# A change to a kernel

A Trainium2 kernel in raw Bass. Each change is traced through the code before it is run; then its result is given, and at the end why.

## The inputs

From the reference program:

~~~python
D_MODEL = 1024
BATCH = 1
SEQ = 1024
DEPTH = 1
DEC_BATCH = 8
DEC_SEQ = 8
PAST_LEN = 1024
PAGE_SIZE = 128
SB_HEADS = 8
SB_HEAD_DIM = 64
SB_WIDTH = SB_HEADS * SB_HEAD_DIM
Q_BLOCK = 128
SB_BIAS_INIT = -6.0
SSM_INNER = D_MODEL
SSM_HEAD_DIM = 64
SSM_HEADS = SSM_INNER // SSM_HEAD_DIM
SSM_GROUPS = 2
SSM_STATE = 128
CONV_WIDTH = 4
SSM_CHUNK = 128
CONV_DIM = SSM_INNER + 2 * SSM_GROUPS * SSM_STATE
PEER_HEADS = 8
PEER_KEYS = 128
PEER_EXPERTS = PEER_KEYS * PEER_KEYS
PEER_KEY_DIM = 256
PEER_TOPK = 16
PEER_TOKEN_BLOCK = 128
EPS = 1e-6
IN_SPLIT_SIZES = (SB_WIDTH, SB_WIDTH, SB_WIDTH, SSM_INNER, CONV_DIM, SSM_HEADS, D_MODEL, D_MODEL)
IN_PROJ_COLS = 3 * SB_WIDTH + SSM_INNER + CONV_DIM + SSM_HEADS + 2 * D_MODEL
kernel_name = 'hybrid_stickbreak_ssd_peer_decode_step'
~~~

The reference program's inputs, by name, type and shape:

~~~text
x_prompt: float32 [1, 1024, 1024]
x_sample: float32 [8, 8, 1024]
cache_k: float32 [1, 80, 128, 8, 64]
cache_v: float32 [1, 80, 128, 8, 64]
state_conv: float32 [1, 8, 3, 1536]
state_ssm: float32 [1, 8, 16, 64, 128]
page_table: int32 [8, 8]
c_prompt: float32 [1, 1024]
c_sample: float32 [8, 1024]
norm1_w: float32 [1, 1024]
norm2_w: float32 [1, 1024]
w_ada: float32 [1, 1024, 6144]
b_ada: float32 [1, 6144]
w_in: float32 [1, 1024, 6160]
sb_bias: float32 [1, 8]
conv_w: float32 [1, 4, 1536]
conv_b: float32 [1, 1536]
dt_bias: float32 [1, 16]
a_log: float32 [1, 16]
d_skip: float32 [1, 16]
ssm_norm_w: float32 [1, 1024]
w_br_attn: float32 [1, 512, 1024]
w_br_ssm: float32 [1, 1024, 1024]
w_out: float32 [1, 1024, 1024]
peer_w_query: float32 [1, 1024, 2048]
peer_keys1: float32 [1, 128, 128]
peer_keys2: float32 [1, 128, 128]
peer_u: float32 [1, 16384, 1024]
peer_v: float32 [1, 16384, 1024]
norm_f_w: float32 [1024]
~~~

## The kernel

This version passes the check below. Parts that the changes do not touch are left out, as marked.

~~~python
from contextlib import ExitStack, contextmanager
import numpy as np
import concourse.bass as bass
from concourse import mybir
ALU = mybir.AluOpType
ACT = mybir.ActivationFunctionType
AX = mybir.AxisListType
F32 = mybir.dt.float32
F16 = mybir.dt.float16
I32 = mybir.dt.int32
U32 = mybir.dt.uint32
P = 128
D = 1024
KC = D // P
SEQ = 1024
NSEQ = 8
LS = 8
TS = NSEQ * LS
# ... lines 19 to 21 left out
HEADS, HD = 8, 64
AW = HEADS * HD
SH, SP_ = 16, 64
NG, NST = 2, 128
CW = 4
CONV = D + 2 * NG * NST
# ... lines 28 to 34 left out
EH, TOPK, NK = 8, 16, 128
GRP = 4
NGRP = NK // GRP
TB = 32
TD = (TILES - 1) * P - TS
NTB = TD // TB
DSPLITS = ((0, TD // 2), (TD // 2, TD // 2))
ND = len(DSPLITS)
FULL = EH * TOPK
BLOCKS = 2
NROWS = BLOCKS * FULL
# ... lines 46 to 60 left out
MOD_FIRST = 2 * KC
# ... lines 62 to 70 left out
    def __init__(self, eng, sem, passed=None):
        self.eng, self.sem, self.passed, self.base, self.n = eng, sem, passed, 0, 0
# ... lines 73 to 90 left out
def constants():
# ... lines 92 to 102 left out
    same = r // LS == q // LS
    c[:TS, C_BTRI:C_BTRI + TS] = same & (r <= q)
    c[:TS, C_BSTRICT:C_BSTRICT + TS] = same & (r < q)
    c[:TS, C_SEQ:C_SEQ + NSEQ] = r // LS == np.arange(NSEQ)[None, :]
    p = np.arange(P)
    c[:, C_PAIR:C_PAIR + TS] = p[:, None] % TS == np.arange(TS)[None, :]
    odd = p // LS % 2
    c[:, C_SIDE], c[:, C_SIDE + 1] = 1 - odd, odd
    return c
def build(nc, a):
    with ExitStack() as top:
        taken = []
        def sem(name):
            taken.append(nc.alloc_semaphore(name=name))
            return taken[-1]
        def keep(name, shape, dt=F32):
            return top.enter_context(nc.sbuf_tensor(name, shape, dt))
# ... lines 120 to 132 left out
        a["u_rows"] = nc.dram_tensor("tmp_u_rows", (NK, P, D), F32, kind="Internal").ap()
        with nc.sbuf_tensor("dt_tok", [P, TILES + 1, SH], F32) as s["dt_tok"]:
            with nc.sbuf_tensor("q", [HD, 2, SEQ], F32) as s["q"], nc.sbuf_tensor("k", [HD, 2, SEQ], F32) as s["k"], \
                    nc.sbuf_tensor("v_tok", [P, TILES + 1, AW], F32) as s["v_tok"]:
                with nc.sbuf_tensor("in_ring", [P, RING, KC, P], F32) as s["w_in"]:
                    s["w_in_loaded"] = [sem(f"w_in{u}") for u in range(RING)]
                    with nc.sbuf_tensor("x", [P, KC, T], F32) as s["x"]:
# ... lines 140 to 145 left out
            with nc.sbuf_tensor("y", [P, KC, T], F32) as s["y"]:
                ssd_phase(nc, a, s, sem)
                with nc.sbuf_tensor("x_again", [P, KC, T], F32) as s["x"]:
# ... lines 149 to 155 left out
        with nc.sbuf_tensor("u_chunks", [P, 4, KC, P], F32) as s["u"], \
                nc.sbuf_tensor("u_parts", [P, 2, 4, KC, P], F16) as s["u16"], \
                nc.sbuf_tensor("score_space", [P, 2 * 2 * EH * NK], F32) as s["scores"], \
                nc.sbuf_tensor("onehot_space", [P, 7 * SUB * NK], F16) as s["onehots"], \
                nc.sbuf_tensor("cand_space", [P, 2, EH, NCAND], F32) as s["cands"]:
            s["first"] = first_group(s)
            with nc.sbuf_tensor("h_parts", [P, 2, KC, T], F16) as s["h16"], \
                    nc.sbuf_tensor("row_top", [P, BLOCKS, 2 * EH, TOPK], F32) as s["row_top"], \
                    nc.sbuf_tensor("row_top_i", [P, BLOCKS, 2 * EH, TOPK], U32) as s["row_top_i"]:
# ... lines 165 to 170 left out
def first_group(s):
    spare = s["cands"][:, :, :, :].rearrange("p c h n -> p (c h n)").bitcast(F16)
    n = GRP * TD
    def v_part(x, j):
        return spare[:, x * D:(x + 1) * D] if j == GRP - 1 else s["u16"][:, x, j, :, :].rearrange("p k e -> p (k e)")
# ... lines 176 to 180 left out
class Norm:
    def __init__(self, nc, sem, name, src, squares, s, psum, chunks=KC, rstd=None, splits=SPLITS):
# ... lines 183 to 197 left out
    def roots(self, act):
        for i, (t0, n) in enumerate(self.splits):
# ... lines 200 to 206 left out
        def add(k, i):
            t0, n = self.splits[i]
            return pe.matmul(self.psum[:, i, 0:n], ones, self.sq[:, k, t0:t0 + n], start=(k == 0),
                             stop=(k == self.chunks - 1))
# ... lines 211 to 219 left out
    def vector(self, dve):
        for i, (t0, n) in enumerate(self.splits):
# ... lines 222 to 225 left out
def modulated(dve, link, s, src, dst, norm_w, shift, scale, scaled, bound=None):
# ... lines 227 to 231 left out
    if bound is not None:
# ... lines 233 to 236 left out
        link.link(dve.tensor_scalar(bound[:, 0:1], bound[:, 0:1], D ** 0.5 * (1 + 2.0 ** -10), None, ALU.mult))
        link.link(dve.tensor_tensor(bound[:, 0:1], bound[:, 0:1], bound[:, 1:2], ALU.max))
        link.mark(dve.tensor_scalar(bound[:, 0:1], bound[:, 0:1], 2.0, None, ALU.mult))
    def per_seq(t):
        return t[:, :, 1:].unsqueeze(3).to_broadcast([P, KC, NSEQ, LS])
# ... lines 242 to 244 left out
    own = dst[:, :, SEQ:T].rearrange("p k (s l) -> p k s l", l=LS)
# ... lines 246 to 253 left out
    def __init__(self, nc, ctx, sem, name, tops, ring, spare=()):
        self.tops, self.ring = tops, ring
# ... lines 256 to 270 left out
    def vector(self, dve, turn, per, k, first=0):
# ... lines 272 to 276 left out
class Turned:
    FILLS = 2
    def __init__(self, nc, ctx, sem, name, a, s, sweep, banks):
        self.a, self.s, self.sweep, self.banks = a, s, sweep, banks
        self.rows = ctx.enter_context(nc.sbuf_tensor(name + "_rows", [P, 2, D], F32))
# ... lines 282 to 288 left out
        at = k * self.FILLS + fill
# ... lines 290 to 298 left out
    def scalar(self, act, turn, per, k, fill, first=0):
        at, slot = k * self.FILLS + fill, k % 2
        if fill == 0:
            act.wait_ge(self.stored[slot], turn * (16 * per // 2) + 16 * (k // 2 + 1))
        act.wait_ge(self.turned, turn * (per * self.FILLS) + at + 1)
        act.copy(self.rows[:, slot, fill * 512:(fill + 1) * 512],
                 self.banks[at % len(self.banks)]).then_inc(self.taken, 1)
        if fill == self.FILLS - 1:
# ... lines 307 to 310 left out
            act.dma_start(to, self.rows[:, slot, :]).then_inc(self.stored[slot], 16)
# ... lines 312 to 318 left out
class Scales:
    ROWS, N = 32, 3
# ... lines 321 to 358 left out
def product(pe, bank, left, right, first, last):
    for x, parts in ((0, (0, 1)), (1, (0,))):
        for q, (t0, n) in enumerate(SPLITS):
# ... lines 362 to 369 left out
def ada_phase(nc, a, s, sem):
    N = 1 + NSEQ
    GROUP = 4
    GROUPS = MOD_FIRST // GROUP
    with ExitStack() as ctx:
        ring = ctx.enter_context(nc.sbuf_tensor("ada_ring", [P, MOD_FIRST, KC, P], F32))
        cond = ctx.enter_context(nc.sbuf_tensor("cond", [P, KC, N], F32))
        rows = ctx.enter_context(nc.sbuf_tensor("mod_rows", [N, MOD_FIRST, P], F32))
# ... lines 378 to 389 left out
        with nc.Block() as block:
# ... lines 391 to 412 left out
            def _(pe):
# ... lines 414 to 427 left out
                for c in range(MOD_FIRST):
                    mm = pe.transpose(turn_ps[:, c, :], rows[:, c, :], s["const"][0:N, C_ID:C_ID + N])
                mm.then_inc(mod_turned, 1)
            @block.vector
            def _(dve):
                def copy_rows(g):
                    dve.wait_ge(mod_summed, g + 1)
                    dve.tensor_copy(rows[:, g * GROUP:(g + 1) * GROUP, :].rearrange("q c m -> q (c m)"),
# ... lines 436 to 446 left out
def project_phase(nc, a, s, sem):
    TURNS = NCH // RING
    with ExitStack() as ctx:
        def sb(name, shape):
            return ctx.enter_context(nc.sbuf_tensor(name, shape, F32))
        ring, w_in = s["w_in"], s["w_in_loaded"]
# ... lines 453 to 461 left out
        raw_s = sb("raw_s", [P, NSEQ, CW - 1 + LS])
# ... lines 463 to 491 left out
        with nc.Block() as block:
# ... lines 493 to 502 left out
            def _(sp):
# ... lines 504 to 512 left out
                for u in range(2):
                    rows = slice(u * HD, (u + 1) * HD)
                    sp.dma_start(s["q"][:, u, :], a["proj"][0, rows, 0:SEQ]).then_inc(heads_in, 16)
                    sp.dma_start(s["k"][:, u, :], a["k_out"][0, rows, 0:SEQ]).then_inc(heads_in, 16)
# ... lines 517 to 572 left out
            def _(act):
# ... lines 574 to 589 left out
                def take(i, func, row0, dest, swept, last=False):
                    for u in range(RING):
# ... lines 592 to 601 left out
                        for j, (t0, n) in enumerate(SPLITS):
# ... lines 603 to 621 left out
                with act.Fori(CH_X // RING, CH_G // RING) as i:
                    act.wait_ge(unit_ready, i + 1)
                    for u in range(RING):
                        b = u % 2
                        for j, (t0, n) in enumerate(SPLITS):
# ... lines 627 to 630 left out
                            if own < n:
                                ins = act.activation(raw_s[:, :, CW - 1:], ps[:, b * NS + j, own:n].rearrange(
                                    "p (s l) -> p s l", l=LS), ACT.Copy, scale=unit[:, :])
# ... lines 634 to 652 left out
            def _(dve):
# ... lines 654 to 679 left out
                def convolve(c):
# ... lines 681 to 683 left out
                    cs = conv[:, SEQ:T].rearrange("p (s l) -> p s l", l=LS)
# ... lines 685 to 687 left out
                    at_s = link.mark(dve.tensor_scalar(cs, raw_s[:, :, 0:LS], tap(0), bias,
                                                       ALU.mult, ALU.add))
                    for j in range(1, CW):
# ... lines 691 to 695 left out
                        ins = dve.scalar_tensor_tensor(cs, raw_s[:, :, j:j + LS], tap(j), cs,
# ... lines 697 to 700 left out
                    dve.tensor_copy(out[:, 1:, :], raw_s[:, :, LS:LS + CW - 1]).then_inc(convolved, 1)
# ... lines 702 to 771 left out
def attend_phase(nc, a, s, sem):
    with ExitStack() as ctx:
        def sb(name, shape):
            return ctx.enter_context(nc.sbuf_tensor(name, shape, F32))
# ... lines 776 to 789 left out
        ROWS = 2 * LS
# ... lines 791 to 847 left out
        V_LOAD_AT = {step: k for k, step in enumerate((*range(1, 9), *range(13, 21)))}
        V_SWEEP_AT = {step: k for k, step in enumerate((*range(3, 11), *range(16, 24)))}
# ... lines 850 to 856 left out
        with nc.Block() as block:
            @block.sync
            def _(sp):
# ... lines 860 to 867 left out
                def load(h, u):
                    row = h * HD if isinstance(h, int) else bass.ds(h * HD, HD)
                    rows = slice(row, row + HD) if isinstance(h, int) else row
                    sp.dma_start(q[:, u, :], q_rows[rows, 0:SEQ]).then_inc(qk_in[u], 16)
                    sp.dma_start(k[:, u, :], k_rows[rows, 0:SEQ]).then_inc(qk_in[u], 16)
# ... lines 873 to 929 left out
            def _(pe):
# ... lines 931 to 940 left out
                def past_scores(i, qs):
# ... lines 942 to 946 left out
                    for q in qs:
# ... lines 948 to 953 left out
                        rows = qz[:, i, q * P:(q + 1) * P]
                        keys = kp[:, q, :, :].rearrange("p j k -> p (j k)")
                        for b in range(2):
                            mm = pe.matmul(zp[:, b * 512:(b + 1) * 512], rows, keys[:, b * 512:(b + 1) * 512],
# ... lines 958 to 1065 left out
            def _(dve):
# ... lines 1067 to 1073 left out
                def blocks():
# ... lines 1075 to 1085 left out
                    for g in range(2):
                        rows = slice(g * HD, (g + 1) * HD)
                        for c in range(NC_):
                            ins = dve.tensor_copy(skewed[rows, c, :, g * LS:(g + 1) * LS],
                                                  qd[rows, c, :].rearrange("p (q l) -> p q l", l=LS))
                    ins.then_inc(ready, 1)
                def new_part(n):
# ... lines 1093 to 1105 left out
                    if n == 7:
                        dve.wait_ge(new_act, 3)
                        for g in range(2):
                            ins = dve.tensor_tensor(
                                new_rows.rearrange("p c (q g l) -> p c q g l", g=2, l=LS)[:, :, :, g, :],
                                wn.rearrange("p (c g) (q l) -> p c g q l", g=2, l=LS)[:, :, g, :, :],
                                strict_s[:, 0:NC_, :].rearrange("p h (q l) -> p h q l", l=LS), ALU.mult)
                        ins.then_inc(new_ready, 1)
                def sample(i, u, n):
# ... lines 1115 to 1122 left out
                    if step == at["soften"]:
# ... lines 1124 to 1127 left out
                        dve.tensor_copy(later_s[:, NPAGE - 1, :].rearrange("p (q g l) -> p g q l", g=2, l=LS),
                                        soft_new[:, heads, :].rearrange("p g (q l) -> p g q l", l=LS))
# ... lines 1130 to 1200 left out
            def _(act):
# ... lines 1202 to 1222 left out
                def keep_values(i):
                    act.wait_ge(op_done, i * 2 + 2)
                    for e in range(2):
                        rows = slice(e * HD, e * HD + ROWS)
                        ins = act.copy(o_rows[rows, :, :], op[rows, :].rearrange("p (x d) -> p x d", d=P))
                    ins.then_inc(o_kept, 1)
                def take_past(i):
# ... lines 1230 to 1232 left out
                    for g in range(2):
                        rows = slice(g * HD, (g + 1) * HD)
                        to = o_s[rows, at, :].rearrange("p o (x e l) -> p (o x) e l", e=2, l=LS)
                        ins = act.copy(to, src[rows, :, :, g * LS:(g + 1) * LS])
# ... lines 1237 to 1262 left out
                def head(i, u):
# ... lines 1264 to 1275 left out
                    def weigh(n):
                        _, _, off = STEPS[n]
                        act.wait_ge(weighted, base + n + 1)
                        if n >= 2:
                            act.wait_ge(pv_done, base + n - 1)
                        act.activation(wgt[:, n % 2, off:HALF], zs[:, n % 4, off:HALF], ACT.Exp,
                                       bias=bias).then_inc(w_ready, 1)
                    def take(half, after):
                        act.wait_ge(pv_done, base + after)
                        rows = slice(half * HD, (half + 1) * HD)
                        act.copy(out[rows, u, :], os_[rows, :]).then_inc(o_taken, 1)
                    log(0)
                    act.wait_ge(o_out[u], (i + 1) * 32)
                    for n in range(1, NSTEP):
                        log(n)
                        weigh(n - 1)
# ... lines 1292 to 1296 left out
                    weigh(NSTEP - 1)
# ... lines 1298 to 1307 left out
def ssd_phase(nc, a, s, sem):
    with ExitStack() as ctx:
        def sb(name, shape):
            return ctx.enter_context(nc.sbuf_tensor(name, shape, F32))
        def ps(name, cols):
            return ctx.enter_context(nc.psum_tensor(name, [P, cols], F32))
# ... lines 1314 to 1317 left out
        st = sb("st", [P, D])
# ... lines 1319 to 1322 left out
        xdt_ = sb("xdt", [P, 2, SH, SP_])
        xend_ = sb("xend", [P, 2, SH, SP_])
# ... lines 1325 to 1327 left out
        grow_ = sb("grow", [P, 2, SH, P])
# ... lines 1329 to 1331 left out
        bc_ps, acs_ps = ps("bc_ps", 512), ps("acs_ps", 512)
        st_ps = xt_ps
        PART = SH // 4
        xc_in, zc_in = [sem(f"ssd_x_in{r}") for r in range(3)], [sem(f"ssd_z_in{r}") for r in range(2)]
        dta_done, spread, xt_done, bc_done = sem("dta_done"), sem("spread"), sem("xt_done"), sem("bc_done")
        xdt_ready, cbm_ready, seg_part, st_taken = (
            sem("xdt_ready"), sem("cbm_ready"), sem("seg_part"), sem("state_taken"))
        grown, seg_exp, tail_in, y_done, st_done, taken = (
            sem("grown"), sem("seg_exp"), sem("tail_in"), sem("y_done"), sem("st_done"), sem("ssd_taken"))
# ... lines 1341 to 1352 stand in the diff
        HALF_RING = RING // 2
        mod_ps = acs_ps[0:1 + NSEQ, :]
        mod_rows = s["h"][0:1 + NSEQ, :, :].rearrange("q k t -> q (k t)")[:, 0:(NMOD - MOD_FIRST) * P].rearrange(
            "q (c m) -> q c m", m=P)
        ada_in, mod_summed, mod_kept = sem("ada_rest_in"), sem("mod_rest_summed"), sem("mod_rest_kept")
        mod_turned = sem("mod_rest_turned")
        h1 = sb("h1", [P, 2, D])
        def heads(t, g):
            return t[:, g * PER_G:(g + 1) * PER_G, :]
        with nc.Block() as block:
            @block.sync
            def _(sp):
# ... lines 1365 to 1375 left out
                    sp.dma_start(zc[:, c % 2, :, 0:cols.stop - cols.start], z_rows[:, :, cols]).then_inc(zc_in[c % 2], 16)
                for c in range(2):
                    load_x(c)
                for c in range(TILES + 1):
                    if c < TILES:
                        sp.wait_ge(mod_summed, c + 1)
                        at = c * RING + MOD_FIRST
                        sp.dma_start(ring[:, :, :, :],
                                     a["w_ada"][at:at + RING].rearrange("c p k m -> p c k m")).then_inc(ada_in, 16)
# ... lines 1385 to 1401 stand in the diff
            @block.tensor
            def _(pe):
                def tri(n):
                    return const[0:n, C_TRI:C_TRI + n] if n == P else const[0:n, C_BTRI:C_BTRI + n]
                def transposed(c, n):
                    pe.wait_ge(xc_in[c % 3], 16 * (c // 3 + 1))
                    if c >= 2:
                        pe.wait_ge(st_taken, c - 1)
                    for k in range(KC):
# ... lines 1411 to 1432 left out
                def results(c, heads_):
# ... lines 1434 to 1439 left out
                    for h in heads_:
                        rows, k = (h % 2) * SP_, h // 2
                        out = y_ps[rows:rows + SP_, k * P:(k + 1) * P]
                        pe.matmul(out, xdt_[:, r, h, :], seg_[:, r, h, :], start=True, stop=False)
                        mm = pe.matmul(out, st[:, h * SP_:(h + 1) * SP_], grow_[:, r, h, :], start=False, stop=True)
# ... lines 1445 to 1495 left out
                both(TILES, n)
                pe.matmul(acs_ps[0:n, 0:SH], tri(n), dta[0:n, TILES, :], start=True, stop=True).then_inc(acs_done, 1)
                for k in range(4):
                    spread_out(TILES, n, k)
                xdt, seg, grow, xend, btok = (x[:, 0] for x in (xdt_, seg_, grow_, xend_, btok_))
                pe.wait_ge(tail_in, TILES + 1)
                for h in range(SH):
                    rows, c = (h % 2) * SP_, h // 2
# ... lines 1504 to 1514 stand in the diff
                    pe.wait_ge(own_b, q + 1)
                    if q:
                        pe.wait_ge(s_free, q)
                    for g in range(NG):
                        mm = pe.matmul(st_ps[:, g * 512:(g + 1) * 512], bseq[0:n, q % 2, g, :],
                                       heads(xend, g)[0:n], start=True, stop=True)
                    mm.then_inc(st_done, 1)
            @block.scalar
# ... lines 1523 to 1549 left out
            def _(dve):
# ... lines 1551 to 1559 left out
                for rows, t in ((P, slice(0, TILES)), (TS, slice(TILES, TILES + 1))):
                    dt = s["dt_tok"][0:rows, t, :]
                    link.link(dve.tensor_tensor(dt, dt, dta[0:rows, t, :], ALU.max))
                    w = neg_a[0:rows, :].unsqueeze(1).to_broadcast([rows, t.stop - t.start, SH])
                    link.link(dve.scalar_tensor_tensor(dta[0:rows, t, :], dt, -1.0, w, ALU.mult, ALU.mult))
# ... lines 1565 to 1567 left out
                def start(c, n):
# ... lines 1569 to 1573 left out
                    for g in range(NG):
                        ins = dve.tensor_tensor(
                            heads(xdt_[:, r], g)[0:n],
                            xt_ps[0:n, g * 512:(g + 1) * 512].rearrange("p (h k) -> p h k", k=SP_),
                            s["dt_tok"][0:n, c, g * PER_G:(g + 1) * PER_G].unsqueeze(2).to_broadcast([n, PER_G, SP_]),
# ... lines 1579 to 1595 left out
                def scale(c, n):
                    r = c % 2
                    grow = grow_[:, r]
                    if n == P:
                        link.link(dve.tensor_copy(decay_[:, r, :], grow[:, :, P - 1]))
                    else:
                        own = grow[:, :, 0:n].rearrange("p h (q l) -> p h q l", l=LS)[:, :, :, LS - 1]
                        link.link(dve.tensor_copy(growth[:, :, :], own))
                    for g in range(NG):
                        ct = xc[:, c % 3, KC + NG + g, 0:n].unsqueeze(1).to_broadcast([P, PER_G, n])
                        x = heads(grow, g)[:, :, 0:n]
# ... lines 1607 to 1626 left out
                def prepare(c):
# ... lines 1628 to 1633 left out
                    dve.tensor_tensor(xend_[:, r, :, :], xdt_[:, r, :, :],
                                      end[:, :].unsqueeze(2).to_broadcast([P, SH, SP_]),
                                      ALU.mult).then_inc(tail_in, 1)
                def finish(c):
                    dve.wait_ge(y_done, c + 1)
                    st3 = st[:, :].rearrange("p (h k) -> p h k", k=SP_)
                    link.link(dve.tensor_tensor(st3, st3, decay_[:, c % 2, :].unsqueeze(2).to_broadcast([P, SH, SP_]),
# ... lines 1641 to 1653 left out
                xdt, seg, grow, xend, btok = (x[:, 0] for x in (xdt_, seg_, grow_, xend_, btok_))
# ... lines 1655 to 1662 left out
                last = seg[0:n, :, 0:n].rearrange("p h (q l) -> p h q l", l=LS)[:, :, :, LS - 1]
                pick = h1[0:n, 0, 0:SH * NSEQ].rearrange("p (h q) -> p h q", q=NSEQ)
                mask = const[0:n, C_SEQ:C_SEQ + NSEQ]
                link.link(dve.tensor_tensor(pick, last, mask.unsqueeze(1).to_broadcast([n, SH, NSEQ]), ALU.mult))
                link.link(dve.tensor_reduce(end[0:n, :], pick, AX.X, ALU.add))
                kernel_(TILES, n)
                dve.tensor_tensor(xend[0:n, :, :], xdt[0:n, :, :],
                                  end[0:n, :].unsqueeze(2).to_broadcast([n, SH, SP_]), ALU.mult).then_inc(tail_in, 1)
                for q in range(NSEQ):
                    slot = q % 2
                    if q >= 2:
                        dve.wait_ge(st_done, TILES + q - 1)
# ... lines 1675 to 1684 stand in the diff
                dve.wait_ge(y_done, TILES + 1)
                close(TILES, slice(SEQ, T), n)
                dve.wait_ge(taken, TILES + 3)
def add_gated(dve, link, dst, gate, src, src_sample, spare):
    for t0, ap in src:
        n = ap.shape[-1]
        dve.scalar_tensor_tensor(dst[:, t0:t0 + n], ap, gate[:, 0:1], dst[:, t0:t0 + n], ALU.mult, ALU.add)
    own = dst[:, SEQ:T].rearrange("p (q l) -> p q l", l=LS)
    g = gate[:, 1:].unsqueeze(2).to_broadcast([P, NSEQ, LS])
    link.link(dve.tensor_tensor(spare, src_sample.rearrange("p (q l) -> p q l", l=LS), g, ALU.mult))
    return dve.tensor_tensor(own, own, spare, ALU.add)
def merge_phase(nc, a, s, sem):
    with ExitStack() as ctx:
        def sb(name, shape):
            return ctx.enter_context(nc.sbuf_tensor(name, shape, F32))
# ... lines 1700 to 1705 left out
        spare = sb("spare", [P, 2, NSEQ, LS])
# ... lines 1707 to 1727 left out
        with nc.Block() as block:
# ... lines 1729 to 1736 left out
            def _(sp):
# ... lines 1738 to 1750 left out
                for u in range(2):
                    sp.wait_ge(br_taken, (KC - 2 + u + 1) * NS)
                    sp.dma_start(wb[:, u, :, :], a["w_out"][u]).then_inc(out_in[u], 16)
                with sp.Fori(1, KC // 2) as i:
                    for u in range(2):
                        sp.wait_ge(mix_done, (i - 1) * (2 * NS) + (u + 1) * NS)
                        sp.dma_start(wb[:, u, :, :], a["w_out"][i * 2 + u]).then_inc(out_in[u], 16)
# ... lines 1758 to 1761 left out
            def _(pe):
# ... lines 1763 to 1767 left out
                with pe.Fori(0, KC // 2) as i:
                    for u in range(2):
                        pe.wait_ge(br_in[u], (i + 1) * 64)
                        for j, (t0, n) in enumerate(SPLITS):
# ... lines 1772 to 1778 left out
                        for j, (t0, n) in enumerate(SPLITS):
# ... lines 1780 to 1788 left out
                with pe.Fori(0, KC // 2) as i:
                    for u in range(2):
                        pe.wait_ge(out_in[u], (i + 1) * 16)
                        pe.wait_ge(mix_taken, i * 2 + u + 1)
                        for j, (t0, n) in enumerate(SPLITS):
# ... lines 1794 to 1815 left out
            def _(dve):
# ... lines 1817 to 1830 left out
                with dve.Fori(0, KC // 2) as i:
                    for u in range(2):
                        dve.wait_ge(br_in[u], (i + 1) * 64)
                        for j, (t0, n) in enumerate(SPLITS):
# ... lines 1835 to 1844 left out
                with dve.Fori(0, KC // 2) as i, link.turns(i, KC // 2, 2):
                    for u in range(2):
# ... lines 1847 to 1851 left out
                        src = [(t0, ps[:, u * NS + j, 0:min(n, SEQ - t0)]) for j, (t0, n) in enumerate(SPLITS)]
# ... lines 1853 to 1859 left out
def query_phase(nc, a, s, sem):
    with ExitStack() as ctx:
        def sb(name, shape, dt=F32):
            return ctx.enter_context(nc.sbuf_tensor(name, shape, dt))
# ... lines 1864 to 1866 left out
        wq16 = s["onehots"][:, 0:4 * D].rearrange("p (c x k e) -> p c x k e", c=2, x=2, k=KC)
        qh = s["onehots"][:, 4 * D:4 * D + 4 * T].bitcast(F32).rearrange("p (c t) -> p c t", c=2)
# ... lines 1869 to 1887 left out
        with nc.Block() as block:
# ... lines 1889 to 1913 left out
            def _(pe):
                def queries(c, beside=None):
# ... lines 1916 to 1920 left out
                    for q, (t0, n) in enumerate(SPLITS):
# ... lines 1922 to 1933 left out
                def scores(c):
                    pe.wait_ge(q_taken, 4 + (c + 1) * NS)
                    for b, (t0, t1) in enumerate(BANK):
# ... lines 1937 to 1951 left out
            def _(act):
                def take(c):
                    if c >= 2:
                        act.wait_ge(sc_done, (c - 1) * 3)
                    for q, (t0, n) in enumerate(SPLITS):
# ... lines 1957 to 1985 left out
            def _(dve):
                link = Chain(dve, chain)
                def take(c):
                    if c >= 2:
                        dve.wait_ge(sc_out[c % 2], 16 * (c // 2))
                    for b, (t0, t1) in enumerate(BANK):
# ... lines 1992 to 2072 left out
    def chunk(self, per=1, off=0, to=1):
        n = (self.n + off) // to * per
        return n if self.i is None else self.i * (TURN // to * per) + n
def dots_phase(nc, a, s, sem):
    with ExitStack() as ctx:
        def sb(name, shape, dt=F32):
            return ctx.enter_context(nc.sbuf_tensor(name, shape, dt))
# ... lines 2080 to 2104 left out
        gl = sb("gelu", [P, 2, TD])
        RR = 4
        spare = sb("u_rows_in", [P, RR - 1, D])
        row = [s["rstd"][:, 0:D]] + [spare[:, r, :] for r in range(RR - 1)]
        h_tok = [s["h16"][:, x, :, TD:T].bitcast(F32) for x in range(BLOCKS)]
        w_stage = s["h"][:, :, :].rearrange("p k t -> p (k t)")[:, 0:2 * NK * TB].rearrange(
            "p (u e t) -> p u e t", u=2, t=TB)
        ps = ctx.enter_context(nc.psum_tensor("dot_ps", [P, ND, 512], F32))
        w_ps = ctx.enter_context(nc.psum_tensor("w_ps", [P, 4, 512], F32))
# ... lines 2114 to 2120 stand in the diff
        rows_kept, row_dotted, row_acted = sem("rows_kept"), sem("row_dotted"), sem("row_acted")
        tok_turned, tok_taken = sem("h_tok_turned"), sem("h_tok_taken")
        val_ready, val_exp, picked, turned, placed, kept = (
            sem("val_ready"), sem("val_exp"), sem("picked"), sem("turned"), sem("placed"), sem("kept"))
        left_ready, second_ready, right_ready, w_done, w_taken = (
            sem("left_ready"), sem("second_ready"), sem("right_ready"), sem("w_done"), sem("w_taken"))
        chain, passed = sem("dots_chain"), sem("dots_passed")
        scales = Scales(nc, lambda n, shape, dt=F32: sb(n + "_v", shape, dt), lambda n: sem(n + "_v"), s, side_ps)
        const, units = s["const"], s["units"]
        group = s["first"]
        EARLY = NTB - P // 2 // TB
# ... lines 2132 to 2153 left out
        def due(x, q):
            slot = x * ND + q
            return [n for n in range(WG) if 4 + n * 28 // WG == slot]
        def due_last(x, q):
            slot = x * ND + q
            return [n for n in range(WG // 2) if 2 + n * 7 // (WG // 2) == slot]
# ... lines 2160 to 2167 left out
        with nc.Block() as block:
            @block.sync
            def _(sp):
# ... lines 2171 to 2195 left out
                for r in range(2):
                    sp.wait_ge(w_out[r], 16 * (EARLY // 2 + 1))
# ... lines 2198 to 2202 left out
                for r in range(2):
                    sp.wait_ge(g_out[r], 16 * GRP // 2)
                sp.dma_start(group["g"], a["g"][0:GRP].rearrange("e p t -> p e t")).then_inc(g_in, 16)
                for r in range(2):
                    sp.wait_ge(w_out[r], 16 * (NTB // 2 + 1))
                load_w(EARLY, NTB)
# ... lines 2209 to 2219 left out
            def _(pe):
# ... lines 2221 to 2247 left out
                def dots(at, beside=None):
                    pe.wait_ge(u_split, at.chunk(off=1))
                    for q, (t0, n) in enumerate(DSPLITS):
# ... lines 2251 to 2287 left out
            def _(act):
# ... lines 2289 to 2295 left out
                def gelu(at, beside=None):
                    r = at.n % 2
                    if at.i is not None or at.n >= 2:
                        act.wait_ge(g_out[r], at.chunk(16, 0, 2))
                    for q, (t0, n) in enumerate(DSPLITS):
# ... lines 2301 to 2306 left out
                    act.dma_start(a["g"][at.chunk()], gl[:, r, :]).then_inc(g_out[r], 16)
# ... lines 2308 to 2315 left out
                def weights(t, n):
                    r = (n // 8) % 2
                    if n % 8 == 0:
                        act.wait_ge(w_out[r], t * 32 + 16 * (n // 16 + 1))
# ... lines 2320 to 2324 left out
                    if n % 8 == 7:
                        act.wait_ge(w_taken, t * WG + (n + 1 + 4))
                        act.dma_start(a["w"][t * 4 + n // 8], w_stage[:, r, :, :]).then_inc(w_out[r], 16)
# ... lines 2328 to 2340 left out
                for r in range(2):
                    act.sem_inc(w_out[r], 16)
# ... lines 2343 to 2372 left out
                for x in range(TAIL):
# ... lines 2374 to 2382 left out
                    if at.n + 2 < NK:
                        lead_part(at)
                    if x == TAIL - 1:
                        lead_v(2)
                    gelu(at, beside)
                    if x == TAIL - 3:
                        lead_v(0)
                    if x == TAIL - 2:
                        lead_v(1)
# ... lines 2392 to 2400 stand in the diff
                g = pick[:, 2, :].rearrange("p (h k) -> p h k", k=TOPK)
                chosen = top_f[:, :, :].rearrange("p (h e) k -> p h e k", e=2)
                lanes_k = lane_k[:, :].unsqueeze(1).to_broadcast([P, HK, TOPK])
                lanes = lane[:, :, :].unsqueeze(1).to_broadcast([P, SUB // 2, NK, 2])
                def done():
                    link.wait(link.base + link.n)
                def apart():
                    done()
                    dve.sem_inc(passed, 1)
# ... lines 2410 to 2426 left out
                def select(t, piece):
# ... lines 2428 to 2464 left out
                    if piece == 10:
# ... lines 2466 to 2469 left out
                        for n, (by, op) in enumerate(((4, ALU.logical_shift_right), (15, ALU.bitwise_and),
# ... lines 2471 to 2555 left out
                rows = iter(range(NROWS))
                def dot_rows(n):
                    for _ in range(n):
                        dot_row(next(rows))
# ... lines 2560 to 2607 left out
                def rest_v(at, j):
                    dve.wait_ge(v_hi, at + 1)
                    dve.scalar_tensor_tensor(group["v_part"](1, j), group["v"][:, j, :],
                                             units[:, V_SCALE:V_SCALE + 1], group["v_part"](0, j), ALU.mult,
                                             ALU.subtract).then_inc(v_split, 1)
                def weigh(j):
                    if j == 0:
                        dve.wait_ge(g_in, 16)
                        dve.wait_ge(w_in, 32)
                    x = group["w"][:, :, j, :]
                    dve.tensor_tensor(x, x, by_block(group["g"][:, j, :]), ALU.mult).then_inc(weighed, 1)
                def rest_a(j):
                    dve.wait_ge(a_hi, j + 1)
                    dve.scalar_tensor_tensor(by_block(group["a"][:, 1, j, :]), group["w"][:, :, j, :],
# ... lines 2622 to 2631 stand in the diff
                dve.wait_ge(row_acted, 1)
                dve.tensor_tensor(s["row_coef"][:, :], row_dot[:, :], s["row_gate"][:, :], ALU.mult)
def sums_phase(nc, a, s, sem):
    with ExitStack() as ctx:
        def sb(name, shape, dt=F32):
            return ctx.enter_context(nc.sbuf_tensor(name, shape, dt))
        group = s["first"]
        w = [group["w"], sb("w_groups", [P, NTB, GRP, TB])]
        gl = group["g"]
        v = [group["v"], sb("v_group", [P, GRP, D])]
        v16_odd = sb("v_parts", [P, 2, GRP, D], F16)
# ... lines 2643 to 2646 left out
        spare = sb("rows_in", [P, RR - 1, D])
        row = [s["rstd"][:, 0:D]] + [spare[:, r, :] for r in range(RR - 1)]
# ... lines 2649 to 2701 left out
        with nc.Block() as block:
            @block.sync
            def _(sp):
                def load_v(g, r):
                    sp.dma_start(v[r][:, :, :], a["v"][g]).then_inc(v_in[r], 16)
                def load_w(g, r):
                    cols = slice(g * GRP, (g + 1) * GRP) if isinstance(g, int) else bass.ds(g * GRP, GRP)
                    sp.dma_start(w[r].rearrange("p b e t -> p b (e t)"),
                                 a["w"][:, :, cols, :].rearrange("b p e t -> p b (e t)")).then_inc(w_in[r], 16)
                def load_g(g):
# ... lines 2712 to 2717 stand in the diff
                    for k in range(KC):
                        if k == 0:
                            sp.wait_ge(v_split, LAST * GRP)
                        if k == 3:
                            sp.wait_ge(a_split, LAST * GRP)
                        if k == 6:
                            sp.wait_ge(row_added, 1 + NROWS)
                        sp.dma_start(x_of(k), a["x_mid"][:, k, :]).then_inc(x_in, 16)
# ... lines 2726 to 2744 left out
            def _(pe):
# ... lines 2746 to 2756 left out
                def total(g, r, i):
                    pe.wait_ge(v_split, g * GRP + GRP)
                    pe.wait_ge(a_split, g * GRP + GRP)
                    for m in range(KC):
                        for q, (t0, n) in enumerate(DSPLITS):
# ... lines 2762 to 2784 left out
                for k in (0, *range(DVE_ADDS + 1, KC)):
# ... lines 2786 to 2789 left out
                    for q, (t0, n) in enumerate(DSPLITS):
# ... lines 2791 to 2795 left out
            def _(act):
# ... lines 2797 to 2804 left out
                    act.wait_ge(sum_done, g * PER)
                    act.wait_ge(v_in[r], i * 16 + 16 * r)
                    for j in range(GRP):
                        lead_v(r, j)
                    for j in range(GRP):
                        lead_a(g, r, j)
                def turn(g, r, i):
                    if not isinstance(g, int) or g < LAST:
# ... lines 2813 to 2818 stand in the diff
                    x = back_ps.rearrange("p (k t) -> p k t", t=P)
                    k = slice(b % 2 * 4, (b % 2 + 1) * 4)
                    act.copy(big[b // 2][:, k, :], x).then_inc(back_taken, 1)
                def square(k):
                    act.wait_ge(dense_gated, k + 1)
                    if k > 2:
                        act.wait_ge(squares_added, k - 2)
                    act.activation(square_of(k), acc[:, k, 0:TD], ACT.Square).then_inc(norm.squared, 1)
                act.wait_ge(weighed, NGRP * GRP)
# ... lines 2828 to 2842 left out
            def _(dve):
                link = Chain(dve, chain)
                def weigh(g, r, i, js):
                    for j in js:
                        if j == 0:
                            dve.wait_ge(w_in[r], i * 16 + 16)
                            dve.wait_ge(g_in, g * 16)
                        x = w[r][:, :, j, :]
                        dve.tensor_tensor(x, x, flat(gl[:, j, :]), ALU.mult).then_inc(weighed, 1)
                def rest_v(g, r, js):
                    for j in js:
                        dve.wait_ge(v_hi, g * GRP + j + 1)
                        dve.scalar_tensor_tensor(v_part(r, 1, j), v[r][:, j, :], units[:, V_SCALE:V_SCALE + 1],
                                                 v_part(r, 0, j), ALU.mult, ALU.subtract).then_inc(v_split, 1)
                def rest_a(g, r, js):
                    for j in js:
                        dve.wait_ge(a_hi, g * GRP + j + 1)
                        dve.scalar_tensor_tensor(flat(a16[r][:, 1, j, :]), w[r][:, :, j, :],
                                                 units[:, A_SCALE:A_SCALE + 1], flat(a16[r][:, 0, j, :]),
                                                 ALU.mult, ALU.subtract).then_inc(a_split, 1)
                def add(g, m):
                    for q, (t0, n) in enumerate(DSPLITS):
                        at = m * ND + q
                        if held(at) and g < LAST:
                            continue
                        dve.wait_ge(sum_done, (g + 1) * PER + at + 1)
                        x = acc[:, m, t0:t0 + n]
                        if g == 0 or held(at):
                            ins = dve.tensor_scalar(x, ps[:, bank(at), 0:n], sum_unit[:, :], None, ALU.mult)
                        else:
                            ins = dve.scalar_tensor_tensor(x, ps[:, bank(at), 0:n], sum_unit[:, :], x, ALU.mult,
                                                           ALU.add)
                        ins.then_inc(held_taken if held(at) else sum_taken, 1)
                def add_row(n):
                    dve.wait_ge(row_in[n % RR], 16 * (n // RR + 1))
                    dve.wait_ge(row_added, n + 1)
# ... lines 2879 to 2889 stand in the diff
                        if more:
                            if m < 2:
                                weigh(n, o, k, (2 * m, 2 * m + 1))
                            elif m < 4:
                                rest_v(n, o, (2 * m - 4, 2 * m - 3))
                            elif m < 6:
                                rest_a(n, o, (2 * m - 8, 2 * m - 7))
                        add(g, m)
                        if g == LAST:
# ... lines 2899 to 2911 left out
                def gated_rows():
                    dve.wait_ge(back_taken, BACKS)
                    own = acc[:, :, SEQ:T].rearrange("p k (q l) -> p k q l", l=LS)
                    gate = s["mod"][:, 5 * KC:6 * KC, 1:].unsqueeze(3).to_broadcast([P, KC, NSEQ, LS])
# ... lines 2916 to 2935 left out
                                            units[:, V_UNIT:V_UNIT + 1], ALU.mult))
                link.link(dve.memset(acc[:, :, TD:T], 0.0))
                dve.sem_inc(row_added, 1)
                for g in range(NGRP):
                    turn(g, g % 2, g // 2)
                norm.vector(dve)
                for k in range(KC):
                    x = acc[:, k, :]
                    dve.scalar_tensor_tensor(x, x, s["par"][:, W_NF + k:W_NF + k + 1], s["rstd"][:, :], ALU.mult,
# ... lines 2945 to 2950 stand in the diff
                    pool.indirect_dma_start(
                        row[n % RR], None, a["v"].rearrange("g p j d -> (g p j) d"),
                        bass.IndirectOffsetOnAxis(s["row_v"][:, n:n + 1], axis=0)).then_inc(row_in[n % RR], 16)
                for n in range(NROWS):
                    fetch_row(n)
                pool.wait_ge(rows_squared, 1)
                for i, n in enumerate((4, 2)):
                    if i > 0:
                        pool.wait_ge(rows_folded, i)
                    to = row_squares[:, 0:n, :]
                    pool.tensor_tensor(to, to, row_squares[:, n:2 * n, :], ALU.add).then_inc(rows_folded, 1)
OUTS = {
    "y_out": (P, KC, T), "k_out": (4, P, T), "v_out": (T, AW), "conv_out": (P, 12, 1 + NSEQ, CW - 1),
    "ssm_out": (1 + NSEQ, NST, D),
# ... lines 2965 to 2972 left out
def laid_out(i):
    x = np.concatenate([i["x_prompt"][0], i["x_sample"].reshape(TS, D)])
    c = np.concatenate([i["c_prompt"], i["c_sample"]])
    w = i["w_in"][0]
    ends = np.cumsum([0, AW, AW, AW, D, CONV, SH, D, D])
    q, k, v, z, xbc, dt, ga, gs = (w[:, ends[n]:ends[n + 1]] for n in range(8))
    par = np.concatenate([
        channels(i["norm1_w"][0]), channels(i["norm2_w"][0]), channels(i["norm_f_w"]),
        channels(i["ssm_norm_w"][0]), channels(np.repeat(i["d_skip"][0], SP_)), channels(i["b_ada"][0]),
# ... lines 2982 to 2985 left out
    return {
# ... lines 2987 to 2995 left out
        "state_ssm": i["state_ssm"][0].reshape(NSEQ, D, NST).transpose(0, 2, 1),
# ... lines 2997 to 3001 left out
        "w_out": chunked(i["w_out"][0]),
# ... lines 3003 to 3005 left out
        "v": i["peer_v"][0].reshape(NK, NGRP, GRP, D).transpose(1, 0, 2, 3),
    }
SCRATCH = {"proj": (NCH, P, T), "o": (AW, T), "x_mid": (P, KC, T), "w": (NTB, P, NK, TB)}
def kernel(**inputs):
# ... lines 3010 to 3022 left out
    y = r["y_out"].transpose(2, 1, 0).reshape(T, D)
# ... lines 3024 to 3026 left out
    ssm = r["ssm_out"].transpose(0, 2, 1).reshape(1 + NSEQ, SH, SP_, NST)
    return (
        y[None, :SEQ], y[SEQ:].reshape(NSEQ, LS, D),
        k[:SEQ].reshape(1, 1, SEQ, HEADS, HD), v[:SEQ].reshape(1, 1, SEQ, HEADS, HD),
        conv[None, :1], ssm[None, :1],
        k[SEQ:].reshape(1, NSEQ, LS, HEADS, HD), v[SEQ:].reshape(1, NSEQ, LS, HEADS, HD),
        conv[None, 1:], ssm[None, 1:],
    )
~~~

## The check

Each version is built for the chip and then run in the instruction-level simulator with its race detector on. The run must end, and the outputs must be finite and agree with the reference within bounds. A version can fail by a data race, a semaphore race, a deadlock, NaN or inf, wrong values, a read of memory that it has not written, or a refusal by the build. The simulator fills memory that was never written with NaN and refuses most reads of bytes that still belong to an earlier tile.

## Change 1, to the kernel above

~~~diff
--- before.py
+++ after.py
@@ -1341,12 +1341,12 @@
         b_ready, acs_done, dta_ready = sem("b_ready"), sem("acs_done"), sem("dta_ready")
         dt_act = sem("dt_act")
         chain = sem("ssd_chain")
-        h0_in, st_out = [sem(f"h0_in{u}") for u in range(2)], [sem(f"st_out{u}") for u in range(2)]
+        h0_in, st_out = [sem(f"h0_in{u}") for u in range(3)], [sem(f"st_out{u}") for u in range(2)]
         last_out = sem("last_out")
         own_b, s_free = sem("own_b"), sem("s_free")
         const, par = s["const"], s["par"]
         ident = const[:, C_ID:C_ID + P]
-        h0 = sb("h0", [P, 2, D])
+        h0 = sb("h0", [P, 3, D])
         bseq = sb("bseq", [P, 2, NG, NST])
         growth = sb("growth", [P, SH, NSEQ])
         ring = sb("ada_rest", [P, RING, KC, P])
@@ -1385,17 +1385,17 @@
                     if c + 2 <= TILES:
                         load_x(c + 2)
                     load_z(c)
+                def load_state(q):
+                    sp.dma_start(h0[:, q % 3, :], a["state_ssm"][q]).then_inc(h0_in[q % 3], 16)
+                for q in range(3):
+                    load_state(q)
                 sp.wait_ge(taken, TILES + 2)
                 sp.dma_start(a["ssm_out"][0], st[:, :]).then_inc(last_out, 16)
                 for q in range(NSEQ):
-                    if q >= 2:
-                        sp.wait_ge(s_free, q - 1)
-                    sp.dma_start(h0[:, q % 2, :], a["state_ssm"][q]).then_inc(h0_in[q % 2], 16)
-                    if q >= 1:
-                        sp.wait_ge(s_free, q)
-                        sp.dma_start(a["ssm_out"][q], h1[:, (q - 1) % 2, :]).then_inc(st_out[(q - 1) % 2], 16)
-                sp.wait_ge(s_free, NSEQ)
-                sp.dma_start(a["ssm_out"][NSEQ], h1[:, (NSEQ - 1) % 2, :]).then_inc(st_out[(NSEQ - 1) % 2], 16)
+                    sp.wait_ge(s_free, q + 1)
+                    if q + 3 < NSEQ:
+                        load_state(q + 3)
+                    sp.dma_start(a["ssm_out"][q + 1], h1[:, q % 2, :]).then_inc(st_out[q % 2], 16)
                 for u in range(2):
                     sp.wait_ge(st_out[u], 16 * (NSEQ // 2))
                 sp.wait_ge(last_out, 16)
@@ -1504,11 +1504,11 @@
                     pe.matmul(y_ps[rows:rows + SP_, c * P:c * P + n], xdt[0:n, h, :], seg[0:n, h, 0:n],
                               start=(c % 4 == 0), stop=True, skip_group_check=True)
                 for q in range(NSEQ):
-                    pe.wait_ge(h0_in[q % 2], 16 * (q // 2 + 1))
+                    pe.wait_ge(h0_in[q % 3], 16 * (q // 3 + 1))
                     for h in range(SH):
                         rows, c = (h % 2) * SP_, h // 2
                         mm = pe.matmul(y_ps[rows:rows + SP_, c * P + q * LS:c * P + (q + 1) * LS],
-                                       h0[:, q % 2, h * SP_:(h + 1) * SP_], grow[:, h, q * LS:(q + 1) * LS],
+                                       h0[:, q % 3, h * SP_:(h + 1) * SP_], grow[:, h, q * LS:(q + 1) * LS],
                                        start=False, stop=True, skip_group_check=True)
                     if q == NSEQ - 1:
                         mm.then_inc(y_done, 1)
@@ -1675,10 +1675,10 @@
                         dve.wait_ge(st_out[slot], 16 * (q // 2))
                     dve.tensor_scalar(bseq[0:n, slot, :, :], btok[0:n, :, :], mask[:, q:q + 1], None,
                                       ALU.mult).then_inc(own_b, 1)
-                    dve.wait_ge(h0_in[slot], 16 * (q // 2 + 1))
+                    dve.wait_ge(h0_in[q % 3], 16 * (q // 3 + 1))
                     link.link(dve.tensor_tensor(
                         h1[:, slot, :].rearrange("p (h k) -> p h k", k=SP_),
-                        h0[:, slot, :].rearrange("p (h k) -> p h k", k=SP_),
+                        h0[:, q % 3, :].rearrange("p (h k) -> p h k", k=SP_),
                         growth[:, :, q].unsqueeze(2).to_broadcast([P, SH, SP_]), ALU.mult))
                     dve.wait_ge(st_done, TILES + q + 1)
                     dve.tensor_tensor(h1[:, slot, :], h1[:, slot, :], st_ps[:, 0:1024], ALU.add).then_inc(s_free, 1)
@@ -2114,7 +2114,7 @@
         pick_ps = ctx.enter_context(nc.psum_tensor("pick_ps", [P, 512], F32))
         side_ps = ctx.enter_context(nc.psum_tensor("side_ps", [P, 512], F32))
         dot_done, gelu_done = sem("dot_done"), sem("gelu_done")
-        g_out = [sem(f"g_out{r}") for r in range(2)]
+        g_out = s["g_out"] = [sem(f"g_out{r}") for r in range(2)]
         w_out = [sem(f"w_out{r}") for r in range(2)]
         sc_in, tile_read = sem("sc_in"), sem("tile_read")
         row_in = [sem(f"u_row_in{r}") for r in range(RR)]
@@ -2392,9 +2392,6 @@
                         lead_v(GRP - 1)
                         act.wait_ge(row_dotted, NROWS)
                         act.activation(row_dot[:, :], row_dot[:, :], ACT.Gelu_apprx_tanh).then_inc(row_acted, 1)
-                for r in range(2):
-                    act.wait_ge(g_out[r], 16 * NK // 2)
-                    act.wait_ge(w_out[r], 16 * (NTB // 2 + 1))
             @block.vector
             def _(dve):
                 link = Chain(dve, chain)
@@ -2622,10 +2619,10 @@
                                              units[:, A_SCALE:A_SCALE + 1], by_block(group["a"][:, 0, j, :]), ALU.mult,
                                              ALU.subtract).then_inc(a_split, 1)
                 rest_v(0, 0)
+                for j in range(GRP):
+                    weigh(j)
                 rest_v(1, 1)
                 rest_v(2, GRP - 1)
-                for j in range(GRP):
-                    weigh(j)
                 rest_v(3, 2)
                 for j in range(GRP):
                     rest_a(j)
@@ -2712,6 +2709,8 @@
                     cols = slice(g * GRP, (g + 1) * GRP) if isinstance(g, int) else bass.ds(g * GRP, GRP)
                     sp.dma_start(gl[:, :, :], a["g"][cols, :, :].rearrange("e p t -> p e t")).then_inc(g_in, 16)
                 sp.sem_inc(w_in[0], 16)
+                for r in range(2):
+                    sp.wait_ge(s["g_out"][r], 16 * NK // 2)
                 load_w(1, 1)
                 load_v(1, 1)
                 def load_x():
@@ -2813,6 +2812,8 @@
                         parts(g + 1, 1 - r, i + r)
                 act.sem_inc(v_hi, GRP)
                 act.sem_inc(a_hi, GRP)
+                for r in range(2):
+                    act.wait_ge(s["g_out"][r], 16 * NK // 2)
                 rounds(act, turn)
                 def take_back(b):
                     act.wait_ge(back_done, b + 1)
@@ -2879,11 +2880,25 @@
                     to, x = big[n // FULL], row[n % RR].rearrange("p (k d) -> p k d", d=P)
                     dve.scalar_tensor_tensor(to, x, s["row_coef"][:, n:n + 1], to, ALU.mult,
                                              ALU.add).then_inc(row_added, 1)
+                def first_turn(m, rows, n, o, k):
+                    for at, x in enumerate(rows):
+                        if 2 + at * (KC - 2) // len(rows) == m:
+                            add_row(x)
+                    if m == KC // 2:
+                        weigh(n, o, k, range(GRP))
+                    if m == KC // 2 + 1:
+                        rest_v(n, o, range(GRP))
+                    if m == KC // 2 + 2:
+                        rest_a(n, o, range(GRP))
                 def turn(g, r, i):
                     more = g < LAST
                     n, o, k = g + 1, 1 - r, i + r
                     rows = range(NROWS * g // WORKED, NROWS * (g + 1) // WORKED) if g < WORKED else ()
                     for m in range(KC):
+                        if g == 0:
+                            add(g, m)
+                            first_turn(m, rows, n, o, k)
+                            continue
                         for at, x in enumerate(rows):
                             if at * KC // len(rows) == m:
                                 add_row(x)
@@ -2945,6 +2960,8 @@
                                              ALU.mult).then_inc(y_ready, 1)
             @block.gpsimd
             def _(pool):
+                for r in range(2):
+                    pool.wait_ge(s["g_out"][r], 16 * NK // 2)
                 def fetch_row(n):
                     if n >= RR:
                         pool.wait_ge(row_added, n - RR + 1 + 1)
~~~

### Trace

1. The hunks in order.
 - ssd: `h0` grows from `[P, 2, D]` to `[P, 3, D]` (+4096 B per partition), and `h0_in` from 2 to 3 semaphores.
 - ssd sync: three state loads go ahead of `taken >= TILES + 2`; the store loop is rewritten.
 - ssd tensor and vector: index `q % 3`, threshold `16 * (q // 3 + 1)`.
 - dots: `g_out` is published as `s["g_out"]`; the end waits on `g_out` and `w_out` are removed from the scalar engine; `weigh` moves ahead of `rest_v(1, 1)`.
 - sums: the sync, scalar and gpsimd queues gain waits on `g_out`; turn 0 on the vector engine uses `first_turn`.

2. `h0` ring, first trips. Loads 0, 1, 2 go to slots 0, 1, 2, each semaphore reaching 16. For q=0 the tensor engine waits `h0_in[0] >= 16`, reads slot 0, then runs the `st_ps` matmuls that raise `st_done`. The vector engine reads slot 0 under the same wait, then waits `st_done >= TILES + 1` and raises `s_free` to 1. Sync then loads state 3 into slot 0. Can that load overtake the tensor engine's read? `st_done` comes from a later matmul on the same engine, and the Trainium skill (TensorE page) says matmuls complete in program order. The vector read goes through `link.link` before the add that carries `s_free`. Both readers precede the overwrite.

3. Middle and last. State 4 has slot 1 and threshold 32; its load follows `s_free >= 2`, after both engines passed the threshold of 16. State 7 has slot 1 and threshold 48 and is loaded at loop q=4 after `s_free >= 5`. Slot 1 receives states 1, 4, 7, totalling 48; slot 2 receives 2 and 5, totalling 32; slot 0 receives 0, 3, 6, totalling 48. At most one load per semaphore is in flight, so no wait can be met by a mixture.

4. Stores. At q the sync engine waits `s_free >= q + 1` and stores `h1[:, q % 2, :]` to `ssm_out[q + 1]`; formerly `ssm_out[q]` took `h1[(q - 1) % 2]`, the same mapping. The vector engine at q=2 waits `st_out[0] >= 16`, which store 0 gives without needing state 2 to finish. Four stores per slot give 64, matching `16 * (NSEQ // 2)`. No cycle appears.

5. The early loads follow the token-tile loop in sync order and need no space but `h0`. Its declaration is its own `sb`, and every write to it in the printed lines is a state load. Other uses in omitted lines cannot be excluded.

6. Space. The growth is 4 KiB. Known large pieces of this phase (`y`, `h`, `grow`, the `ada_rest` ring, `h0`, `h1`) leave several sizes in omitted lines, so the total cannot be formed. Nothing printed shows an overrun.

7. Removed end waits in dots, `w_out`. They protected stores from `w_stage` into `a["w"]`. Does another engine hold the full count? Dots sync has `sp.wait_ge(w_out[r], 16 * (NTB // 2 + 1))` before `load_w(EARLY, NTB)`. That is the same threshold, so all `w` stores are complete before sync leaves the phase.

8. Removed end waits, `g_out`. The last stores out of `gl` ([P, 2, TD], 6656 B) into `a["g"]` may remain in flight when the dots phase ends. Two hazards follow: reads of `a["g"]` in DRAM, and reuse of the freed `gelu` bytes.
 DRAM: sums sync waits both semaphores at `16 * NK // 2` = 1024 (64 stores per slot) before `load_w(1, 1)`; only a `sem_inc` is printed ahead of it, and `load_g` is called after. Covered. The threshold is the final total and hence attainable.

9. Freed bytes: who writes new sums tensors? Sync loads `w_groups` and `v_group` after its wait. The scalar engine writes `v_parts` and the odd `a` parts in `rounds`, after its wait; the two `sem_inc`s before it write no memory. Gpsimd fetches into `rows_in` after its wait. Vector writes of `rest_v` wait on `v_hi`. For group 1 that needs scalar increments past `GRP`, hence past `g_out`; `rest_a` likewise. `add_row` waits on `row_in`, hence gpsimd's wait.

10. Vector writes without such a chain: `dve.memset(acc[:, :, TD:T], 0.0)`, the set-up in lines 2916 to 2935, and `add(0, m)`, whose `sum_done` comes from group 0 products that need nothing from `g_out`. Do `acc` or `sum_unit` lie on the old `gl`? Their allocation is left out. `acc` has the shape of the long-lived `h`, whose `w_stage` contents are finished by step 7, but that identity is not printed. The point stays open as the principal risk.

11. `weigh` moved in dots. It waits `g_in >= 16` and `w_in >= 32`. The sync load of `w` needs scalar's `w` stores, and the printed scalar tail waits on no `v_split`, so the vector engine standing there blocks nobody it depends on through a printed line. `group["w"]` was filled by the same sync loads under the same semaphore. `rest_v` semaphore counts keep their order 0, 1, 2, 3.

12. `first_turn`, g=0. `add(0, m)` runs first each m. At m=4 `weigh(1, 1, 0, range(4))`, at m=5 `rest_v`, at m=6 `rest_a`. Could the tensor engine stall on group 1 inside `total(0)`? It waits only `v_split >= 4` and `a_split >= 4` on printed lines, for the group 0 parts that dots made. The scalar engine's `lead_v` for group 1 precedes `lead_a`, so `rest_v` at m=5 and `rest_a` at m=6 find their producers free to run once `weigh` is done. Each j is handled once, so counts of `weighed`, `v_split`, `a_split` match later thresholds.

13. Rows in turn 0: `2 + at * 6 // len(rows)` runs from 2 to at most 7, monotone, so every row is added once and in order. `continue` skips only the ordinary body; `if g == LAST` cannot apply to g=0 with 32 groups.

14. Weighing: ring, store and reorder all close on printed lines. The riskiest access is the reuse of `gelu` bytes while its last stores run. It is closed for three engines by the `g_out` waits, and for most vector writes through `v_hi` and `row_in`; only early writes to `acc` and small tensors hang on unseen placement. A pass is forecast, with a data race as the alternative.

Verdict before the run: it passes the check (chance of passing: 68 in 100).

### Result

The version passed the check. It also gave the right result on a Trainium2 chip.

## Why change 1 passed

A near version failed with a data race:

~~~text
RaceCondition: Single-core race (core 0)
WRITE(rows_in) without proper synchronization with prior op READ(gelu) that updates g_out1 to 1024, but this WRITE only waited on g_out1 >= 1008 since its last clear or decrement (106 increments before that are not counted). Both are SDMA packets (numbered per (queue, engine) ring, over the whole run, in the order their producers registered them): prior is packets on HWDGE queue of Activation (qActDynamicHW) engines 0,1,2,3,4,5,6,7,8,9,10,11,12,13,14,15 (#405 on engine 0); current is packets on SWDGE queue 0 (qPoolDynamic) engines 0,1,2,3,4,5,6,7,8,9,10,11,12,13,14,15 (#753 on engine 0): diffe [cut]
[cut]
~~~

From that version to this one:

~~~diff
--- before.py
+++ after.py
@@ -2813,4 +2813,6 @@
                 act.sem_inc(v_hi, GRP)
                 act.sem_inc(a_hi, GRP)
+                for r in range(2):
+                    act.wait_ge(s["g_out"][r], 16 * NK // 2)
                 rounds(act, turn)
                 def take_back(b):
@@ -2959,4 +2961,6 @@
             @block.gpsimd
             def _(pool):
+                for r in range(2):
+                    pool.wait_ge(s["g_out"][r], 16 * NK // 2)
                 def fetch_row(n):
                     if n >= RR:
~~~

The change drops the scalar engine's closing waits on `g_out` in `dots_phase`, which in the kernel before kept the phase from ending while stores were still reading `gl`. The `gelu` bytes are then free for new tensors. The easiest break is `row[n % RR]`, partly `rows_in`, which `pool.indirect_dma_start` writes for its first RR rows with no other printed wait. What keeps it right is `pool.wait_ge(s["g_out"][r], 16 * NK // 2)` above `fetch_row`.

The near version lacked that wait and the scalar one. Its message names the pair: a Pool-queue DMA writing `rows_in` against an Activation-queue DMA reading `gelu`, which raises `g_out1` to 1024. The write was ordered only after 1008 = 16 * 63, the value the last reuse of that slot needs in `act.wait_ge(g_out[r], at.chunk(16, 0, 2))`; 64 stores make 1024. So the last store was uncovered.

The rule comes from the message and the Trainium skill's DMA page: only the full completion count shows that a DMA has finished, and DMAs on different queues are not ordered against each other. The scalar wait holds back that engine's own writes in `rounds` likewise; a version with only one of the two waits is not run. Removing the closing `w_out` waits is covered by the same threshold on the sync queue.

The trace in hindsight. Step 9 decided it: it asked who first writes the freed `gelu` bytes and named gpsimd's fetch into `rows_in` and the wait before it, the very pair in the message. The recounts hold: 64 stores per slot, 1024, slot sums 48, 48 and 32, rows placed at 2 to 7.

Three rest on left-out lines. Step 12's "It waits only `v_split >= 4` and `a_split >= 4`" cannot be read off, since the rest of `total` is not printed; step 11's scalar tail has gaps too; step 5 admits its own. Step 10's doubt about `acc` and the set-up writes, and step 6's about space, are settled for this build by its passing the check; where `acc` lies stays unprinted.

To carry over. When a phase's closing wait on its output DMAs is removed, list every queue in the next phase that may write the freed bytes, and check that each has the full final count of that semaphore before its first write, unless that write's packets come behind the stores' packets that read those bytes on the same ring; the count that allowed the last slot reuse is one store short.
